# A change to a kernel

A Trainium2 kernel in Tile for eight cores. Each change is traced through the code before it is run; then its result is given, and at the end why.

## The inputs

From the reference program:

~~~python
D_MODEL = 1024
BATCH = 1
SEQ = 1024
DEPTH = 1
MEM_LEN = 256
HEAD_DIM = 64
NSA_HEADS = 8
NSA_GROUPS = 2
NSA_HPG = NSA_HEADS // NSA_GROUPS
NSA_WIDTH = NSA_HEADS * HEAD_DIM
KV_WIDTH = NSA_GROUPS * HEAD_DIM
CMP_BLOCK = 32
CMP_STRIDE = 16
CMP_HIDDEN = 256
SLC_BLOCK = 64
SLC_TOPK = 16
WINDOW = 512
NSA_Q_BLOCK = 64
FORCE = 1e6
CONV_WIDTH = 512
CONV_KSIZE = 31
MEM_HEADS = 4
MEM_HEAD_DIM = 128
MEM_WIDTH = MEM_HEADS * MEM_HEAD_DIM
N_BRANCH = 3
D_FF = -(-8 * D_MODEL // (3 * 256)) * 256
IN_COLS = NSA_WIDTH + 6 * KV_WIDTH + 3 * NSA_HEADS + 2 * CONV_WIDTH + MEM_WIDTH + N_BRANCH * D_MODEL
RMS_EPS = 1e-6
LN_EPS = 1e-5
kernel_name = "nsa_conformer_memxattn_gated_hybrid"
_drawn_inputs = setup_float32
def setup_float32(seed: int = 0) -> dict:
    key = jax.random.key(0)
    k = jax.random.split(key, 24)
    f32 = jnp.float32
    L = DEPTH
    def nrm(kk, shape, fan_in):
        return jax.random.normal(kk, shape, f32) * (fan_in ** -0.5)
    def gain(kk, shape):
        return 1.0 + 0.02 * jax.random.normal(kk, shape, f32)
    def small(kk, shape):
        return 0.01 * jax.random.normal(kk, shape, f32)
    return {
        "x": jax.random.normal(k[0], (BATCH, SEQ, D_MODEL), f32),
        "mem": jax.random.normal(k[1], (BATCH, MEM_LEN, D_MODEL), f32),
        "norm_mix": gain(k[2], (L, D_MODEL)),
        "w_in": nrm(k[3], (L, D_MODEL, IN_COLS), D_MODEL),
        "nsa_qk_norm": gain(k[4], (L, 4, HEAD_DIM)),
        "cmp_pos": 2.0 * small(k[5], (L, 2, CMP_BLOCK, HEAD_DIM)),
        "cmp_w1": nrm(k[6], (L, 2, CMP_BLOCK * HEAD_DIM, CMP_HIDDEN), CMP_BLOCK * HEAD_DIM),
        "cmp_w2": nrm(k[7], (L, 2, CMP_HIDDEN, HEAD_DIM), CMP_HIDDEN),
        "w_nsa_out": nrm(k[8], (L, NSA_WIDTH, D_MODEL), NSA_WIDTH),
        "conv_w": nrm(k[9], (L, CONV_KSIZE, 1, CONV_WIDTH), CONV_KSIZE),
        "conv_b": small(k[10], (L, CONV_WIDTH)),
        "conv_ln_g": gain(k[11], (L, CONV_WIDTH)),
        "conv_ln_b": small(k[12], (L, CONV_WIDTH)),
        "w_conv_out": nrm(k[13], (L, CONV_WIDTH, D_MODEL), CONV_WIDTH),
        "norm_mem": gain(k[14], (L, D_MODEL)),
        "w_mem_kv": nrm(k[15], (L, D_MODEL, 2 * MEM_WIDTH), D_MODEL),
        "mem_qk_norm": gain(k[16], (L, 2, MEM_HEAD_DIM)),
        "w_mem_out": nrm(k[17], (L, MEM_WIDTH, D_MODEL), MEM_WIDTH),
        "w_out": nrm(k[18], (L, D_MODEL, D_MODEL), D_MODEL),
        "norm_ffn": gain(k[19], (L, D_MODEL)),
        "w_gate": nrm(k[20], (L, D_MODEL, D_FF), D_MODEL),
        "w_up": nrm(k[21], (L, D_MODEL, D_FF), D_MODEL),
        "w_down": nrm(k[22], (L, D_FF, D_MODEL), D_FF),
    }
def setup_float32(seed=0):
    import zlib
    import numpy as np
    out = dict(_drawn_inputs(seed))
    spreads = {}
    factors = {'norm_mix': 6.408,
     'nsa_qk_norm': 8.0,
     'cmp_pos': 31.723,
     'conv_b': 39.999,
     'conv_ln_g': 32.906,
     'conv_ln_b': 182.206,
     'norm_mem': 8.0,
     'mem_qk_norm': 8.0,
     'norm_ffn': 14.336}
    for name, (base, spread) in spreads.items():
        noise = np.random.default_rng([zlib.crc32(name.encode()), seed]).standard_normal(out[name].shape)
        drawn = base * np.exp(spread * noise) if base else spread * noise
        out[name] = __import__('jax').numpy.asarray(drawn.astype(out[name].dtype))
    for name, factor in factors.items():
        out[name] = (out[name] * factor).astype(out[name].dtype)
    return out
def setup_inputs():
    return {k: jnp.asarray(v).astype(jnp.bfloat16) for k, v in setup_float32(0).items()}
~~~

## The kernel

This version passes the check below. Parts that the changes do not touch are left out, as marked.

~~~python
from contextlib import ExitStack
import concourse.bass as bass
from concourse import mybir
from concourse.masks import make_identity
BF = mybir.dt.bfloat16
F32 = mybir.dt.float32
I32 = mybir.dt.int32
AF = mybir.ActivationFunctionType
OP = mybir.AluOpType
AX = mybir.AxisListType
G = [list(range(8))]
NEG = -1.0e30
KB = 1024
# ... lines 14 to 22 left out
def kernel(tc, ins, outs):
    nc = tc.nc
    V, A, PL, PE, SY = nc.vector, nc.scalar, nc.gpsimd, nc.tensor, nc.sync
    x_d = ins["x"][0]
    w_in = ins["w_in"][0]
    out_d = outs[0][0]
    with tc.sbuf_pool(name="sb", bufs=1) as pool, tc.psum_pool(name="tp", bufs=2) as tpp, tc.psum_pool(name="mm", bufs=2) as mmp, tc.psum_pool(name="sp", bufs=2) as sp:
        def T(name, shape, dt, off):
            return pool.tile(shape, dt, name=name, offset=off)
# ... lines 32 to 34 left out
        def N(name, shape, dt):
            sz = 4 if dt == F32 else 2
            for s in shape[1:]:
                sz *= s
            sz = (sz + 31) // 32 * 32
            t = pool.tile(shape, dt, name=name, offset=cur[0])
            cur[0] += sz
            return t
        def tps():
            return tpp.tile([128, 1024], BF, name="tpsum", tag="tp")
        def mms():
            return mmp.tile([128, 512], F32, name="mmsum", tag="mm")
        def sps():
            return sp.tile([128, 1024], F32, name="ssum", tag="s")
        F0, F1, WBR = 0, 24 * KB, 48 * KB
        WOUT, F2, F3 = 72 * KB, 88 * KB, 108 * KB
        WDB = 128 * KB
# ... lines 52 to 60 left out
        hg = N("hg", [128, 256], F32)
        hg2 = N("hg2", [128, 256], F32)
        hgb = N("hgb", [128, 4, 64], BF)
# ... lines 64 to 70 left out
        qsq = N("qsq", [128, 8, 64], F32)
        qn = N("qn", [128, 8, 64], F32)
        qhl = N("qhl", [128, 8, 128], BF)
# ... lines 74 to 81 left out
        cth = N("cth", [64, 1024], BF)
        U = N("U", [128, 1056], BF)
        Dg = N("Dg", [128, 16, 64], BF)
        dmask = N("dmask", [128, 64], BF)
        cwb = N("cwb", [128, 16], BF)
        cbB = N("cbB", [128, 64], BF)
        cn = N("cn", [128, 8, 64], F32)
        csq = N("csq", [128, 8, 64], F32)
        cy = N("cy", [128, 8, 64], BF)
        czf = N("czf", [128, 1024], F32)
        cthf = N("cthf", [128, 1024], BF)
        st = N("st", [128, 16], F32)
        stA = N("stA", [128, 8, 16], F32)
        st2 = N("st2", [128, 16], F32)
        stv = N("stv", [128, 8], F32)
        str_ = N("str", [128, 8], F32)
        kvA = N("kvA", [128, 65, 16], BF)
        kcn = N("kcn", [64, 128], F32)
        kcs = N("kcs", [64, 64], F32)
        kcd = N("kcd", [64, 2, 64], BF)
# ... lines 102 to 110 left out
        memT = N("memT", [128, 8, 256], BF)
        wmkv = N("wmkv", [128, 8, 128], BF)
        kvf = N("kvf", [128, 2, 128], F32)
        kvq = N("kvq", [128, 2, 128], F32)
        kvs = N("kvs", [128, 256], BF)
        kvall = N("kvall", [128, 8, 256], BF)
        QMQ = cur[0]
        kmT = N("kmT", [128, 4, 256], BF)
        qm = N("qm", [128, 4, 128], F32)
        qmhl = N("qmhl", [128, 4, 2, 128], BF)
# ... lines 121 to 124 left out
        mqk = N("mqk", [128, 2, 128], BF)
        gsel = N("gsel", [128, 128], F32)
        Pc = N("Pc", [128, 512], BF)
        PcT = N("PcT", [128, 1024], BF)
        msm = N("msm", [128, 40], F32)
        kvB = N("kvB", [128, 64, 16], BF)
# ... lines 131 to 134 left out
        GMO = cur[0]
        gmo = N("gmo", [128, 8, 3, 128], BF)
        QT = cur[0]
        kvr = N("kvr", [128, 8, 512], BF)
        PB = cur[0]
        Pb = [N(f"P{i}", [128, 1024], BF) for i in range(3)]
        PTb = [N(f"PT{i}", [128, 1024], BF) for i in range(3)]
        osrc = N("osrc", [128, 8, 128], BF)
        orecv = N("orecv", [128, 8, 128], BF)
        omT = N("omT", [128, 4, 128], BF)
        m3 = N("m3", [128, 1024], F32)
# ... lines 146 to 155 left out
        gk = N("gk", [128, 3, 64], F32)
        stg = N("stg", [128, 128], BF)
        stT = N("stT", [128, 96], F32)
        kcT = N("kcT", [128, 64], BF)
        vcb = N("vcb", [64, 64], BF)
        gmask = N("gmask", [128, 1], F32)
# ... lines 162 to 168 stand in the diff
        assert cur[0] <= 212800, cur[0]
# ... lines 170 to 186 stand in the diff
        SYNC = mybir.DependencyInfo(mybir.DependencyClass.Sync, mybir.DependencyReason.DATA)
        pre = []
        def preload(dst, src):
            d = SY.dma_start(out=dst, in_=src)
            if len(pre) >= 3:
                tc.add_manual_dep(d.ins, pre[-3].ins.name, SYNC, reason="few loads in flight")
            pre.append(d)
            return d
        def wcols(c0, n):
            return w_in[:, bass.ds(c0, n)].rearrange("(c p) f -> p c f", p=128)
        SY.dma_start(out=xo[:], in_=x_d[bass.ds(pid * 128, 128), :])
        SY.dma_start(out=gB[:], in_=ins["norm_mix"][0:1, :].to_broadcast([128, 1024]))
        SY.dma_start(out=mo[:], in_=ins["mem"][0][bass.ds(pid * 32, 32), :])
        SY.dma_start(out=gmB[:], in_=ins["norm_mem"][0:1, :].to_broadcast([32, 1024]))
        SY.dma_start(out=qkn[:], in_=ins["nsa_qk_norm"][0:1].to_broadcast([128, 4, 64]))
        for c0 in range(0, 8, 4):
            SY.dma_start(out=wkv[:, c0:c0 + 4, :], in_=w_in[c0 * 128:(c0 + 4) * 128, 512:1280].rearrange("(c p) f -> p c f", p=128))
        SY.dma_start(out=wq[:, :, 0:64], in_=wcols(pid * 64, 64))
        SY.dma_start(out=wq[:, :, 64:67], in_=wcols(pid * 3 + 1280, 3))
# ... lines 206 to 208 left out
        PL.tensor_scalar(out=sm[:, 0:1], in0=sm[:, 0:1], scalar1=1.0 / 1024, scalar2=1e-6, op0=OP.mult, op1=OP.add)
        pow_(sm[:, 1:2], sm[:, 0:1], 1)
        tp = tps()
        for hf in range(2):
            sl = slice(hf * 512, (hf + 1) * 512)
# ... lines 214 to 220 left out
        with tc.collective(replica_groups=G, shared_outs=[xa[:]], sems=1) as cc:
            (r,) = cc.sems
            inc = cc.remote_dma_broadcast_einops(xa[:].rearrange("p r c f -> p r (c f)"), xsrc[:].rearrange("p c f -> p (c f)"), remote_sem=r, repeat="R p f -> S p R f")
            cc.wait_inc(r, inc, acquire=[xa[:]])
        PL.memset(mdiag[:], 0.0)
        PL.affine_select(out=mdiag[:], in_=mdiag[:], compare_op=OP.is_ge, fill=NEG, base=0, pattern=[[-1, 128]], channel_multiplier=1)
        PL.memset(mwin[:], 0.0)
        PL.affine_select(out=mwin[:], in_=mwin[:], compare_op=OP.is_gt, fill=NEG, base=0, pattern=[[1, 128]], channel_multiplier=-1)
        PL.memset(mcmp[:], 0.0)
        PL.affine_select(out=mcmp[:], in_=mcmp[:], compare_op=OP.is_ge, fill=NEG, base=-31, pattern=[[128, 8], [-16, 64]], channel_multiplier=1)
        PL.memset(gmask[:], 1.0)
        PL.affine_select(out=gmask[:], in_=gmask[:], compare_op=OP.is_ge, fill=0.0, base=-31, pattern=[[0, 1]], channel_multiplier=1)
# ... lines 233 to 238 left out
        V.scalar_tensor_tensor(out=mn[:], in0=mo[:], scalar=msm[0:32, 1:2], in1=gmB[:], op0=OP.mult, op1=OP.mult)
        tp = tps()
# ... lines 241 to 243 left out
        with tc.collective(replica_groups=G, shared_outs=[mall[:]], sems=1) as cc:
            (r,) = cc.sems
            inc = cc.remote_dma_broadcast_einops(mall[:], msrc[:], remote_sem=r, repeat="R p f -> S p R f")
            cc.wait_inc(r, inc, acquire=[mall[:]])
        gates = {}
        def early(dst, src, gate_=None):
            d = preload(dst, src)
            if gate_ is not None and gates.get(id(gate_), 0) < 3:
                gates[id(gate_)] = gates.get(id(gate_), 0) + 1
                tc.add_manual_dep(d.ins, gate_.ins.name, SYNC, reason="exchange first")
# ... lines 254 to 262 left out
        SY.dma_start(out=cbB[:], in_=ins["conv_b"][0:1, :].to_broadcast([128, 64]))
# ... lines 264 to 273 left out
        V.tensor_reduce(out=sm[:, 4:8], in_=ksq[:], axis=AX.X, op=OP.add)
# ... lines 275 to 283 left out
        tp = tps()
# ... lines 285 to 291 left out
        with tc.collective(replica_groups=G, shared_outs=[kvr[:]], sems=1) as cc:
            (r,) = cc.sems
            inc = cc.remote_dma_broadcast_einops(kvr[:], kvsrc[:], remote_sem=r, rearrange="R p S f -> S p R f")
            cc.wait_inc(r, inc, acquire=[kvr[:]])
# ... lines 296 to 299 left out
        for c0 in range(0, 8, 4):
# ... lines 301 to 303 left out
        ET = mybir.EngineType
        isk = msm[:, 16:17]
# ... lines 306 to 308 left out
        V.tensor_copy(isk, msm[:, bass.ds(pidV + 8, 1)])
        lnT, cw, posT = stT[:, 16:18], stT[:, 32:48], stT[:, 64:96]
        def gather(dst, src):
            with tc.collective(replica_groups=G, shared_outs=[dst], sems=1) as cc:
                (r,) = cc.sems
                inc = cc.remote_dma_broadcast_einops(dst, src, remote_sem=r, repeat="R p f -> S p R f")
                cc.wait_inc(r, inc, acquire=[dst])
        def exchange(dst, src, own):
            with tc.collective(replica_groups=G, shared_outs=[own], sems=1) as cc:
# ... lines 318 to 325 stand in the diff
                for c in range(8):
                    PE.matmul(psv[:, t, 0:67], lhsT=xa[:, t, c, :], rhs=wq[:, c, 0:67], start=(c == 0), stop=(c == 7))
            A.activation(qsq[:], psv[:, :, 0:64], AF.Square)
            A.activation(gate[:], psv[:, :, 64:67], AF.Tanh, scale=0.5)
            tp = tps()
# ... lines 331 to 337 stand in the diff
                ps = mms()
                for c in range(8):
# ... lines 340 to 351 stand in the diff
                A.copy(U[64:128, 29 + hf * 512:29 + (hf + 1) * 512], U[0:64, sl])
            tp = tps()
# ... lines 354 to 391 stand in the diff
            for hc in range(2):
                for j in range(32):
                    for kv in range(2):
                        p0 = 64 * kv
                        rhs = kvB[p0:p0 + 64, :, j] if j < 16 else kvA[p0:p0 + 64, 1:65, j - 16]
                        PE.matmul(hps[kv][:, hc * 64:(hc + 1) * 64], lhsT=w1[p0:p0 + 64, j, hc * 128:(hc + 1) * 128], rhs=rhs, start=(j == 0), stop=(j == 31))
        def comp1():
            hps = cst["hps"]
            for kv in range(2):
                V.tensor_copy(msm[:, 2 + 2 * kv:4 + 2 * kv], hps[kv][:, 63:128:64])
# ... lines 402 to 425 stand in the diff
        def gm_part(b, hf):
            ps = mms()
            for c in range(8):
                PE.matmul(ps[:], lhsT=wgm[:, c, b * 128:(b + 1) * 128], rhs=xa[:, hf * 4:hf * 4 + 4, c, :], start=(c == 0), stop=(c == 7))
            A.activation(gmT[:, hf * 4:(hf + 1) * 4, b, :], ps[:].rearrange("p (s f) -> p s f", s=4), AF.Tanh, scale=0.5)
        def gm_exchange():
            exchange(gmo[:].rearrange("p r b f -> p r (b f)"), gmT[:].rearrange("p s b f -> p s (b f)"), gmo[:])
        def memq1():
            ps = mms()
            for c in range(8):
                PE.matmul(ps[:], lhsT=xsrc[:, c, :], rhs=wqm[:, c, :], start=(c == 0), stop=(c == 7))
            qmq = T("qmq", [128, 4, 128], F32, QMQ)
            A.activation(qmq[:].rearrange("p a b -> p (a b)"), ps[:], AF.Square)
# ... lines 439 to 451 stand in the diff
                    PE.transpose(tp[:, (t * 2 + i) * 128:(t * 2 + i + 1) * 128], qmhl[:, t, i, :], ident[:])
            A.copy(qmT[:].rearrange("p a b f -> p (a b f)"), tp[:])
        def mem_k():
            tp = tps()
            for h_ in range(4):
                for i in range(2):
# ... lines 458 to 481 stand in the diff
            ust[u] = [s_, None]
            if u == "mem":
                for t in range(4):
                    for i in range(2):
                        PE.matmul(s_[:, t * 256:(t + 1) * 256], lhsT=qmT[:, t, i, :], rhs=kmT[:, t, :], start=(i == 0), stop=(i == 1))
                V.tensor_reduce(out=msm[:, 32:36], in_=s_[:].rearrange("p (t f) -> p t f", t=4), axis=AX.X, op=OP.max, negate=True)
                for t in range(4):
                    A.activation(Pm[:, t, :], s_[:, t * 256:(t + 1) * 256], AF.Exp, bias=msm[:, 32 + t:33 + t], accum_out=msm[:, 36 + t:37 + t])
# ... lines 490 to 504 left out
            while a < W:
                e = min(W, (a // 512 + 1) * 512)
                PE.matmul(s_[:, a:e], lhsT=qT[:, j * 128:(j + 1) * 128], rhs=kvr[:, lo + a // 128:lo + e // 128, k0:k0 + 128], start=True, stop=False, skip_group_check=True)
                a = e
            PE.matmul(s_[:, W - 128:W], lhsT=ident[:], rhs=mdiag[:], start=False, stop=True, skip_group_check=True)
            if br == 0 and j >= 4:
# ... lines 511 to 520 stand in the diff
            if u == "mem":
                for t in range(4):
                    for i in range(2):
                        PE.transpose(tp[:, (t * 2 + i) * 128:(t * 2 + i + 1) * 128], Pm[:, t, i * 128:(i + 1) * 128], ident[:])
                V.tensor_copy(PmT[:].rearrange("p a b f -> p (a b f)"), tp[:])
                return
            if u == "cmp":
                for j in range(8):
                    PE.transpose(tp[0:64, j * 128:(j + 1) * 128], Pc[:, j * 64:(j + 1) * 64], ident[:])
                A.copy(PcT[0:64, :], tp[0:64, :])
                return
            j, br = u
            lo = max(0, j - 4) if br == 0 else 0
            W = (j + 1 - lo) * 128
            n = ust[u][1]
            for k in range(W // 128):
                PE.transpose(tp[:, k * 128:(k + 1) * 128], Pb[n % 3][:, k * 128:(k + 1) * 128], ident[:])
            if br == 0:
# ... lines 539 to 544 stand in the diff
                for t in range(4):
                    for i in range(2):
                        PE.matmul(ps[:, t * 128:(t + 1) * 128], lhsT=PmT[:, t, i, :], rhs=kvall[:, 4 + t, i * 128:(i + 1) * 128], start=(i == 0), stop=(i == 1))
                V.reciprocal(msm[:, 36:40], msm[:, 36:40])
                V.tensor_tensor(out=omn[:], in0=ps[:].rearrange("p (t f) -> p t f", t=4), in1=msm[:, 36:40].unsqueeze(2).to_broadcast([128, 4, 128]), op=OP.mult)
                return
            if u == "cmp":
                for j in range(8):
                    PE.matmul(ps[:, j * 64:(j + 1) * 64], lhsT=PcT[0:63, j * 128:(j + 1) * 128], rhs=vcb[0:63, :], start=True, stop=True)
                V.reciprocal(sc[:, 0:8], den[:, 0:8])
                V.tensor_tensor(out=sc[:, 0:8], in0=sc[:, 0:8], in1=gate[:, :, 0], op=OP.mult)
                V.tensor_tensor(out=oc[:], in0=ps[:].rearrange("p (j f) -> p j f", j=8), in1=sc[:, 0:8].unsqueeze(2).to_broadcast([128, 8, 64]), op=OP.mult)
                return
            j, br = u
            lo = max(0, j - 4) if br == 0 else 0
            W = (j + 1 - lo) * 128
            n = ust[u][1]
            col = 8 + br * 8 + j
# ... lines 563 to 569 stand in the diff
                V.scalar_tensor_tensor(out=o1[:, j, :], in0=ps[:, 0:64], scalar=sc[:, col:col + 1], in1=o1[:, j, :], op0=OP.mult, op1=OP.add)
        def mem_o():
            tp = tps()
            for t in range(4):
                PE.transpose(tp[:, t * 128:(t + 1) * 128], omn[:, t, :], ident[:])
            A.copy(omT[:].rearrange("p a f -> p (a f)"), tp[:, 0:512])
        def out_part(j0, j1):
            V.tensor_tensor(out=onat[:, j0:j1], in0=o1[:, j0:j1], in1=oc[:, j0:j1], op=OP.add)
            tp = tps()
            for t in range(j0, j1):
# ... lines 580 to 614 stand in the diff
        def ffn_load(gi):
            f0, nf = FG[gi]
            g_ = T(f"wg{gi}", [128, 8, nf * 128], BF, foff[gi])
            u_ = T(f"wu{gi}", [128, 8, nf * 128], BF, foff[gi] + nf * 2048)
            for c0 in range(0, 8, 2):
# ... lines 620 to 663 stand in the diff
            preload(wdB[:, c0:c0 + 2, :], ins["w_down"][0][1536 + c0 * 128:1536 + (c0 + 2) * 128, :].rearrange("(c p) f -> p c f", p=128))
        for c0 in range(0, 12, 2):
            preload(wdA[:, c0:c0 + 2, :], ins["w_down"][0][c0 * 128:(c0 + 2) * 128, :].rearrange("(c p) f -> p c f", p=128))
        at(QT)
# ... lines 668 to 670 left out
        ob = N("ob", [128, 1024], BF)
# ... lines 672 to 674 left out
        for c in range(8):
            for hf in range(2):
                sl = slice(hf * 512, (hf + 1) * 512)
                PE.matmul(hps_[:, sl], lhsT=mT[:, c, :], rhs=wout[:, c, sl], start=(c == 0), stop=(c == 7))
        for hf in range(2):
            sl = slice(hf * 512, (hf + 1) * 512)
            V.scalar_tensor_tensor(out=h[:, sl], in0=hps_[:, sl], scalar=0.5, in1=xo[:, sl], op0=OP.mult, op1=OP.add)
            A.activation(junk2[:, sl], h[:, sl], AF.Square, accum_out=sm[:, 16 + hf:17 + hf])
        V.tensor_tensor(out=sm[:, 18:19], in0=sm[:, 16:17], in1=sm[:, 17:18], op=OP.add)
        V.tensor_scalar(out=sm[:, 18:19], in0=sm[:, 18:19], scalar1=1.0 / 1024, scalar2=1e-6, op0=OP.mult, op1=OP.add)
        pow_(sm[:, 19:20], sm[:, 18:19], 1)
        for hf in range(2):
            sl = slice(hf * 512, (hf + 1) * 512)
# ... lines 688 to 692 left out
        actT = T("actT", [128, 22, 128], BF, GMO)
# ... lines 694 to 701 left out
        for i0 in range(0, 22, 4):
            cs_ = chunks[i0:i0 + 4]
            w_ = len(cs_) * 128
            s_ = sps()
# ... lines 706 to 712 left out
            A.activation(th[:, 0:w_], s_[:, 0:w_], AF.Tanh, scale=0.5)
            V.scalar_tensor_tensor(out=gg[:, 0:w_], in0=th[:, 0:w_], scalar=1.0, in1=s_[:, 0:w_], op0=OP.add, op1=OP.mult)
            for i, (f, gi, k) in enumerate(cs_):
                V.tensor_tensor(out=actT[:, f, :], in0=gg[:, i * 128:(i + 1) * 128], in1=s_[:, 512 + i * 128:512 + (i + 1) * 128], op=OP.mult)
        order = [c[0] for c in chunks]
# ... lines 718 to 732 stand in the diff
~~~

## The check

Each version is built for the chip and then run in the instruction-level simulator with its race detector on. The run must end, and the outputs must be finite and agree with the reference within bounds. A version can fail by a data race, a semaphore race, a deadlock, NaN or inf, wrong values, a read of memory that it has not written, or a refusal by the build. The simulator fills memory that was never written with NaN and refuses most reads of bytes that still belong to an earlier tile. Tile gives a tile its slot at its first write; tiles of one tag take their slots in the order in which the code first writes them, while other ready work may be reordered; a deadlock over slots is found when the kernel is built.

## Change 1, to the kernel above

~~~diff
--- before.py
+++ after.py
@@ -162,7 +162,7 @@
         neghalf = N("neghalf", [128, 4], F32)
         gate = N("gate", [128, 8, 3], F32)
         sm = N("sm", [128, 32], F32)
-        nw = N("nw", [128, 3, 8], F32)
+        nw = N("nw", [128, 4, 8], F32)
         nmx = N("nmx", [128, 24], F32)
         den = N("den", [128, 24], F32)
         sc = N("sc", [128, 24], F32)
@@ -170,17 +170,41 @@
         def pow_(out, in_, n, np_=128):
             PL.tensor_tensor(out=out, in0=in_, in1=neghalf[0:np_, 0:n], op=OP.pow)
         ncount = [0]
-        def rsqrt(y, xx, scale, eps):
+        def rsqrt_steps(y, xx, scale, eps):
             n = y.shape[-1]
-            k = ncount[0] % 3
+            k = ncount[0] % 4
             ncount[0] += 1
             a = nw[0:y.shape[0], k, 0:n]
-            V.tensor_scalar(out=xx, in0=xx, scalar1=scale, scalar2=eps, op0=OP.mult, op1=OP.add)
-            V.tensor_scalar(out=y.bitcast(I32), in0=xx.bitcast(I32), scalar1=-0.5, scalar2=1597463007.0, op0=OP.mult, op1=OP.add)
+            steps = [
+                lambda: V.tensor_scalar(out=xx, in0=xx, scalar1=scale, scalar2=eps, op0=OP.mult, op1=OP.add),
+                lambda: V.tensor_scalar(out=y.bitcast(I32), in0=xx.bitcast(I32), scalar1=-0.5, scalar2=1597463007.0, op0=OP.mult, op1=OP.add),
+            ]
             for _ in range(2):
-                V.scalar_tensor_tensor(out=a, in0=y, scalar=-0.5, in1=xx, op0=OP.mult, op1=OP.mult)
-                V.tensor_tensor(out=a, in0=a, in1=y, op=OP.mult)
-                V.scalar_tensor_tensor(out=y, in0=a, scalar=1.5, in1=y, op0=OP.add, op1=OP.mult)
+                steps += [
+                    lambda: V.scalar_tensor_tensor(out=a, in0=y, scalar=-0.5, in1=xx, op0=OP.mult, op1=OP.mult),
+                    lambda: V.tensor_tensor(out=a, in0=a, in1=y, op=OP.mult),
+                    lambda: V.scalar_tensor_tensor(out=y, in0=a, scalar=1.5, in1=y, op0=OP.add, op1=OP.mult),
+                ]
+            return steps
+        def rsqrt(y, xx, scale, eps):
+            for f in rsqrt_steps(y, xx, scale, eps):
+                f()
+        pend = {"V": [], "A": []}
+        def tick(e, n=1):
+            while n and pend[e]:
+                f = pend[e].pop(0)
+                if not isinstance(f, str):
+                    f()
+                    n -= 1
+        def drip(e, tag, *steps):
+            for f in steps:
+                pend[e] += f if isinstance(f, list) else [f]
+            pend[e].append(tag)
+        def need(e, tag):
+            while tag in pend[e]:
+                f = pend[e].pop(0)
+                if not isinstance(f, str):
+                    f()
         V.memset(stg[:], 0.0)
         V.memset(neghalf[:], -0.5)
         pid = SY.partition_id()
@@ -318,8 +342,10 @@
                 (r,) = cc.sems
                 inc = cc.remote_dma_broadcast_einops(dst, src, remote_sem=r, rearrange="R p S f -> S p R f")
                 cc.wait_inc(r, inc, acquire=[own])
+        cst = {}
         def mix_front():
             V.tensor_copy(memT[:].rearrange("p c (r f) -> p c r f", r=8), mall[:].rearrange("p r (c f) -> p c r f", c=8))
+            V.scalar_tensor_tensor(out=gsel[:], in0=mqk[:, 0, :], scalar=float(128 ** -0.5), in1=mqk[:, 1, :], op0=OP.mult, op1=OP.mult)
             qp = sps()
             psv = qp[:].rearrange("p (t f) -> p t f", t=8)
             for t in range(8):
@@ -331,7 +357,19 @@
             PE.transpose(tp[:, 0:96], stg[0:96, :], ident[0:96, 0:96])
             V.tensor_copy(stT[:, 16:96], tp[:, 16:96])
             V.tensor_scalar(out=cwb[:], in0=cw, scalar1=0.5, scalar2=None, op0=OP.mult)
-            V.tensor_tensor(out=Dg[:], in0=dmask[:].unsqueeze(1).to_broadcast([128, 16, 64]), in1=cwb[:].unsqueeze(2).to_broadcast([128, 16, 64]), op=OP.mult)
+            PL.tensor_tensor(out=Dg[:], in0=dmask[:].unsqueeze(1).to_broadcast([128, 16, 64]), in1=cwb[:].unsqueeze(2).to_broadcast([128, 16, 64]), op=OP.mult)
+            V.tensor_reduce(out=sm[:, 12:20], in_=qsq[:], axis=AX.X, op=OP.add)
+            drip("V", "gsel",
+                 lambda: V.tensor_scalar(out=gsel[:], in0=gsel[:], scalar1=-1.0, scalar2=isk, op0=OP.add, op1=OP.mult),
+                 lambda: V.tensor_scalar(out=sm[:, 2:4], in0=lnT, scalar1=0.5, scalar2=None, op0=OP.mult),
+                 lambda: V.tensor_scalar(out=gsel[:], in0=gsel[:], scalar1=1.0, scalar2=None, op0=OP.add),
+                 lambda: V.tensor_scalar(out=gate[:], in0=gate[:], scalar1=1.0, scalar2=0.5, op0=OP.add, op1=OP.mult),
+                 lambda: V.tensor_copy(kvA[:, 64, :], posT[:, 16:32]),
+                 lambda: V.tensor_tensor(out=gate[:, 0, 0:1], in0=gate[:, 0, 0:1], in1=gmask[:], op=OP.mult),
+                 lambda: V.tensor_copy(kvB[:, 63, :], posT[:, 0:16]))
+            for f in rsqrt_steps(sm[:, 20:28], sm[:, 12:20], 1.0 / 64, 1e-6):
+                f()
+                tick("V")
             cv = []
             for hf in range(2):
                 sl = slice(hf * 512, (hf + 1) * 512)
@@ -340,12 +378,16 @@
                     PE.matmul(ps[:], lhsT=wcv[:, c, :], rhs=xa[:, hf * 4:hf * 4 + 4, c, :], start=(c == 0), stop=(c == 7))
                 A.activation(cth[:, sl], ps[64:128, :], AF.Tanh, scale=0.5)
                 cv.append(ps)
-                if hf == 0:
-                    V.tensor_reduce(out=sm[:, 12:20], in_=qsq[:], axis=AX.X, op=OP.add)
-                    rsqrt(sm[:, 20:28], sm[:, 12:20], 1.0 / 64, 1e-6)
-                    V.tensor_tensor(out=qn[:], in0=psv[:, :, 0:64], in1=sm[:, 20:28].unsqueeze(2).to_broadcast([128, 8, 64]), op=OP.mult)
-                    V.tensor_copy(qhl[:, :, 0:64], qn[:])
-                    V.tensor_tensor(out=qhl[:, :, 64:128], in0=qn[:], in1=qhl[:, :, 0:64], op=OP.subtract)
+            V.tensor_tensor(out=qn[:], in0=psv[:, :, 0:64], in1=sm[:, 20:28].unsqueeze(2).to_broadcast([128, 8, 64]), op=OP.mult)
+            V.tensor_copy(qhl[:, :, 0:64], qn[:])
+            V.tensor_tensor(out=qhl[:, :, 64:128], in0=qn[:], in1=qhl[:, :, 0:64], op=OP.subtract)
+            mk = sps()
+            for i in range(2):
+                for c in range(8):
+                    PE.matmul(mk[:, i * 128:(i + 1) * 128], lhsT=memT[:, c, i * 128:(i + 1) * 128], rhs=wmkv[:, c, :], start=(c == 0), stop=(c == 7))
+            A.copy(kvf[:].rearrange("p a b -> p (a b)"), mk[:, 0:256])
+            for i in range(2):
+                A.activation(kvq[:, i, :], kvf[:, i, :], AF.Square, accum_out=msm[:, 18 + i:19 + i])
             for hf in range(2):
                 sl = slice(30 + hf * 512, 30 + (hf + 1) * 512)
                 V.scalar_tensor_tensor(out=U[0:64, sl], in0=cth[:, hf * 512:(hf + 1) * 512], scalar=1.0, in1=cv[hf][0:64, :], op0=OP.add, op1=OP.mult)
@@ -354,38 +396,29 @@
             for t in range(8):
                 PE.transpose(tp[:, t * 128:(t + 1) * 128], qhl[:, t, :], ident[:])
             V.tensor_copy(qT[:], tp[:])
-            ps = mms()
-            for i in range(2):
-                for c in range(8):
-                    PE.matmul(ps[:, i * 128:(i + 1) * 128], lhsT=memT[:, c, i * 128:(i + 1) * 128], rhs=wmkv[:, c, :], start=(c == 0), stop=(c == 7))
-            A.copy(kvf[:].rearrange("p a b -> p (a b)"), ps[:, 0:256])
-            for i in range(2):
-                A.activation(kvq[:, i, :], ps[:, i * 128:(i + 1) * 128], AF.Square, accum_out=msm[:, 18 + i:19 + i])
-            V.scalar_tensor_tensor(out=gsel[:], in0=mqk[:, 0, :], scalar=float(128 ** -0.5), in1=mqk[:, 1, :], op0=OP.mult, op1=OP.mult)
-            V.tensor_scalar(out=gsel[:], in0=gsel[:], scalar1=-1.0, scalar2=isk, op0=OP.add, op1=OP.mult)
-            V.tensor_scalar(out=gsel[:], in0=gsel[:], scalar1=1.0, scalar2=None, op0=OP.add)
-            rsqrt(msm[:, 20:22], msm[:, 18:20], 1.0 / 128, 1e-6)
-            V.tensor_scalar(out=msm[:, 20:22], in0=msm[:, 20:22], scalar1=-1.0, scalar2=isk, op0=OP.add, op1=OP.mult)
-            V.tensor_scalar(out=msm[:, 20:22], in0=msm[:, 20:22], scalar1=1.0, scalar2=None, op0=OP.add)
-            for i in range(2):
-                V.scalar_tensor_tensor(out=kvs[:, i * 128:(i + 1) * 128], in0=kvf[:, i, :], scalar=msm[:, 20 + i:21 + i], in1=gsel[:], op0=OP.mult, op1=OP.mult)
+            V.tensor_copy(kvA[:, 0:64, :].rearrange("p (r a) b -> p r (a b)", r=8), kvr[:, :, 256:384])
+            V.tensor_copy(kvB[:, 0:63, :], kvA[:, 0:63, :])
+            drip("V", "memkv", rsqrt_steps(msm[:, 20:22], msm[:, 18:20], 1.0 / 128, 1e-6),
+                 lambda: V.tensor_scalar(out=msm[:, 20:22], in0=msm[:, 20:22], scalar1=-1.0, scalar2=isk, op0=OP.add, op1=OP.mult),
+                 lambda: V.tensor_scalar(out=msm[:, 20:22], in0=msm[:, 20:22], scalar1=1.0, scalar2=None, op0=OP.add),
+                 [(lambda i=i: V.scalar_tensor_tensor(out=kvs[:, i * 128:(i + 1) * 128], in0=kvf[:, i, :], scalar=msm[:, 20 + i:21 + i], in1=gsel[:], op0=OP.mult, op1=OP.mult)) for i in range(2)])
+        def mem_gather():
+            need("V", "memkv")
             gather(kvall[:], kvs[:])
+        def taps():
             cps = mms()
             for t in range(8):
                 for k in range(16):
                     PE.matmul(cps[:, t * 64:(t + 1) * 64], lhsT=U[:, t * 128 + 2 * k:t * 128 + 2 * k + 128], rhs=Dg[:, k, :], start=(k == 0), stop=(k == 15))
-            V.tensor_scalar(out=gate[:], in0=gate[:], scalar1=1.0, scalar2=0.5, op0=OP.add, op1=OP.mult)
-            V.tensor_tensor(out=gate[:, 0, 0:1], in0=gate[:, 0, 0:1], in1=gmask[:], op=OP.mult)
-            V.tensor_copy(kvA[:, 0:64, :].rearrange("p (r a) b -> p r (a b)", r=8), kvr[:, :, 256:384])
-            V.tensor_copy(kvA[:, 64, :], posT[:, 16:32])
-            V.tensor_copy(kvB[:, 63, :], posT[:, 0:16])
-            V.tensor_copy(kvB[:, 0:63, :], kvA[:, 0:63, :])
-            V.tensor_tensor(out=cn[:], in0=cps[:].rearrange("p (t f) -> p t f", t=8), in1=cbB[:].unsqueeze(1).to_broadcast([128, 8, 64]), op=OP.add)
+            cst["cps"] = cps
+        def conv_stats():
+            V.tensor_tensor(out=cn[:], in0=cst["cps"][:].rearrange("p (t f) -> p t f", t=8), in1=cbB[:].unsqueeze(1).to_broadcast([128, 8, 64]), op=OP.add)
+            A.activation(csq[:], cn[:], AF.Square)
             V.tensor_reduce(out=st[:, 0:8], in_=cn[:], axis=AX.X, op=OP.add)
-            A.activation(csq[:], cn[:], AF.Square)
-            V.tensor_reduce(out=st[:, 8:16], in_=csq[:], axis=AX.X, op=OP.add)
+            drip("V", "cstat", lambda: V.tensor_reduce(out=st[:, 8:16], in_=csq[:], axis=AX.X, op=OP.add))
+        def stat_gather():
+            need("V", "cstat")
             gather(stA[:], st[:])
-        cst = {}
         def comp0():
             cst["hps"] = [mms(), mms()]
             hps = cst["hps"]
@@ -402,24 +435,28 @@
             for kv in range(2):
                 V.tensor_tensor(out=hg[:, kv * 128:(kv + 1) * 128].rearrange("p (a b) -> p a b", a=2), in0=hps[kv][:, 0:128].rearrange("p (a b) -> p a b", a=2),
                                 in1=msm[:, 2 + 2 * kv:4 + 2 * kv].unsqueeze(2).to_broadcast([128, 2, 64]), op=OP.add)
-            V.tensor_tensor(out=hg2[:], in0=hg[:], in1=hg[:], op=OP.mult)
-            V.tensor_scalar(out=hg2[:], in0=hg2[:], scalar1=0.044715, scalar2=1.0, op0=OP.mult, op1=OP.add)
-            V.tensor_tensor(out=hg2[:], in0=hg2[:], in1=hg[:], op=OP.mult)
+            drip("V", "gelu",
+                 lambda: V.tensor_tensor(out=hg2[:], in0=hg[:], in1=hg[:], op=OP.mult),
+                 lambda: V.tensor_scalar(out=hg2[:], in0=hg2[:], scalar1=0.044715, scalar2=1.0, op0=OP.mult, op1=OP.add),
+                 lambda: V.tensor_tensor(out=hg2[:], in0=hg2[:], in1=hg[:], op=OP.mult))
+        def comp1b():
+            need("V", "gelu")
             A.activation(hg2[:], hg2[:], AF.Tanh, scale=0.7978845608028654)
+            drip("V", "hgb", lambda: V.scalar_tensor_tensor(out=hgb[:].rearrange("p a b -> p (a b)"), in0=hg2[:], scalar=1.0, in1=hg[:], op0=OP.add, op1=OP.mult))
         def comp2():
-            V.scalar_tensor_tensor(out=hgb[:].rearrange("p a b -> p (a b)"), in0=hg2[:], scalar=1.0, in1=hg[:], op0=OP.add, op1=OP.mult)
+            need("V", "hgb")
             kcp = mms()
             for kv in range(2):
                 for hc in range(2):
                     PE.matmul(kcp[0:64, kv * 64:(kv + 1) * 64], lhsT=hgb[:, kv * 2 + hc, :], rhs=w2[:, kv, hc, :], start=(hc == 0), stop=(hc == 1))
             A.activation(kcn[:], kcp[0:64, 0:128], AF.Copy, scale=0.5)
-            A.activation(kcs[:], kcp[0:64, 0:64], AF.Square, scale=0.5, accum_out=msm[0:64, 6:7])
-        def comp3():
-            rsqrt(msm[0:64, 7:8], msm[0:64, 6:7], 1.0 / 64, 1e-6)
-            V.tensor_copy(vcb[:], kcn[:, 64:128])
-            V.scalar_tensor_tensor(out=kcd[:], in0=kcn[:, 0:64].unsqueeze(1).to_broadcast([64, 2, 64]), scalar=msm[0:64, 7:8],
-                                   in1=gk[0:64, 0, :].unsqueeze(1).to_broadcast([64, 2, 64]), op0=OP.mult, op1=OP.mult)
+            A.activation(kcs[:], kcn[:, 0:64], AF.Square, accum_out=msm[0:64, 6:7])
+            drip("V", "kcd", rsqrt_steps(msm[0:64, 7:8], msm[0:64, 6:7], 1.0 / 64, 1e-6),
+                 lambda: V.tensor_copy(vcb[:], kcn[:, 64:128]),
+                 lambda: V.scalar_tensor_tensor(out=kcd[:], in0=kcn[:, 0:64].unsqueeze(1).to_broadcast([64, 2, 64]), scalar=msm[0:64, 7:8],
+                                                in1=gk[0:64, 0, :].unsqueeze(1).to_broadcast([64, 2, 64]), op0=OP.mult, op1=OP.mult))
         def comp4():
+            need("V", "kcd")
             tp = tps()
             PE.transpose(tp[:, 0:64], kcd[:].rearrange("p a f -> p (a f)"), ident[0:64, 0:64])
             A.copy(kcT[:], tp[:, 0:64])
@@ -439,13 +476,15 @@
             A.copy(qm[:].rearrange("p a b -> p (a b)"), ps[:])
             cst["qmq"] = qmq
         def memq2():
-            V.tensor_reduce(out=msm[:, 24:28], in_=cst["qmq"][:], axis=AX.X, op=OP.add)
-            rsqrt(msm[:, 28:32], msm[:, 24:28], 1.0 / 128, 1e-6)
             bc = msm[:, 28:32].unsqueeze(2).to_broadcast([128, 4, 128])
-            V.tensor_tensor(out=qm[:], in0=qm[:], in1=bc, op=OP.mult)
-            V.tensor_copy(qmhl[:, :, 0, :], qm[:])
-            V.tensor_tensor(out=qmhl[:, :, 1, :], in0=qm[:], in1=qmhl[:, :, 0, :], op=OP.subtract)
+            qmq = cst["qmq"]
+            drip("V", "memq", lambda: V.tensor_reduce(out=msm[:, 24:28], in_=qmq[:], axis=AX.X, op=OP.add),
+                 rsqrt_steps(msm[:, 28:32], msm[:, 24:28], 1.0 / 128, 1e-6),
+                 lambda: V.tensor_tensor(out=qm[:], in0=qm[:], in1=bc, op=OP.mult),
+                 lambda: V.tensor_copy(qmhl[:, :, 0, :], qm[:]),
+                 lambda: V.tensor_tensor(out=qmhl[:, :, 1, :], in0=qm[:], in1=qmhl[:, :, 0, :], op=OP.subtract))
         def memq3():
+            need("V", "memq")
             tp = tps()
             for t in range(4):
                 for i in range(2):
@@ -458,24 +497,46 @@
                     PE.transpose(tp[:, (h_ * 2 + i) * 128:(h_ * 2 + i + 1) * 128], kvall[:, h_, i * 128:(i + 1) * 128], ident[:])
             V.tensor_copy(kmT[:].rearrange("p a f -> p (a f)"), tp[:])
         def convln1():
-            V.tensor_reduce(out=st2[:], in_=stA[:].rearrange("p r s -> p s r"), axis=AX.X, op=OP.add)
-            V.tensor_scalar(out=st2[:], in0=st2[:], scalar1=1.0 / 512, scalar2=None, op0=OP.mult)
-            V.tensor_tensor(out=stv[:], in0=st2[:, 0:8], in1=st2[:, 0:8], op=OP.mult)
-            V.tensor_tensor(out=stv[:], in0=st2[:, 8:16], in1=stv[:], op=OP.subtract)
-            rsqrt(str_[:], stv[:], 1.0, 1e-5)
-            V.tensor_scalar(out=sm[:, 2:4], in0=lnT, scalar1=0.5, scalar2=None, op0=OP.mult)
-            V.scalar_tensor_tensor(out=st2[:, 8:16], in0=st2[:, 0:8], scalar=-1.0, in1=str_[:], op0=OP.mult, op1=OP.mult)
+            drip("V", "ln",
+                 lambda: V.tensor_reduce(out=st2[:], in_=stA[:].rearrange("p r s -> p s r"), axis=AX.X, op=OP.add),
+                 lambda: V.tensor_scalar(out=st2[:], in0=st2[:], scalar1=1.0 / 512, scalar2=None, op0=OP.mult),
+                 lambda: V.tensor_tensor(out=stv[:], in0=st2[:, 0:8], in1=st2[:, 0:8], op=OP.mult),
+                 lambda: V.tensor_tensor(out=stv[:], in0=st2[:, 8:16], in1=stv[:], op=OP.subtract),
+                 rsqrt_steps(str_[:], stv[:], 1.0, 1e-5),
+                 lambda: V.scalar_tensor_tensor(out=st2[:, 8:16], in0=st2[:, 0:8], scalar=-1.0, in1=str_[:], op0=OP.mult, op1=OP.mult))
         def convln2():
-            for t in range(8):
-                A.activation(cy[:, t, :], cn[:, t, :], AF.Identity, scale=str_[:, t:t + 1], bias=st2[:, 8 + t:9 + t])
+            need("V", "ln")
+            drip("A", "cy", [(lambda t=t: A.activation(cy[:, t, :], cn[:, t, :], AF.Identity, scale=str_[:, t:t + 1], bias=st2[:, 8 + t:9 + t])) for t in range(8)])
         def convln3():
+            need("A", "cy")
             tp = tps()
             for t in range(8):
                 PE.transpose(tp[64:128, t * 128:(t + 1) * 128], cy[:, t, :], ident[:])
             A.activation(czf[64:128, :], tp[64:128, :], AF.Identity, scale=sm[64:128, 2:3], bias=sm[64:128, 3:4])
-            A.activation(cthf[64:128, :], czf[64:128, :], AF.Tanh)
+            drip("A", "cth", [(lambda h_=h_: A.activation(cthf[64:128, h_ * 512:(h_ + 1) * 512], czf[64:128, h_ * 512:(h_ + 1) * 512], AF.Tanh)) for h_ in range(2)])
         def convln4():
-            V.scalar_tensor_tensor(out=osrc[64:128].rearrange("p s f -> p (s f)"), in0=cthf[64:128, :], scalar=1.0, in1=czf[64:128, :], op0=OP.add, op1=OP.mult)
+            need("A", "cth")
+            for h_ in range(2):
+                sl = slice(h_ * 512, (h_ + 1) * 512)
+                V.scalar_tensor_tensor(out=osrc[64:128].rearrange("p s f -> p (s f)")[:, sl], in0=cthf[64:128, sl], scalar=1.0, in1=czf[64:128, sl], op0=OP.add, op1=OP.mult)
+            exchange(orecv[64:128], osrc[64:128], orecv[64:128])
+        def conv_pack():
+            cpk = cst["cpk"]
+            A.copy(cpk[0:64], orecv[64:128, 0:8:2, :])
+            V.tensor_copy(cpk[64:128], orecv[64:128, 1:8:2, :])
+        def pre_merge(b, hf):
+            cpk, ctmp = cst["cpk"], cst["ctmp"]
+            wt, xt = (wmo, omT) if b == 2 else (wco, cpk)
+            ps = mms()
+            for f in range(4):
+                fs = slice((hf * 4 + f) * 128, (hf * 4 + f + 1) * 128)
+                for c in range(4):
+                    PE.matmul(ps[:, f * 128:(f + 1) * 128], lhsT=wt[:, c, fs], rhs=xt[:, c, :], start=(c == 0), stop=(c == 3))
+            sl = slice(hf * 512, (hf + 1) * 512)
+            dst = m3[:, sl] if b == 2 else ctmp[:, hf, :]
+            V.scalar_tensor_tensor(out=dst.rearrange("p (r f) -> p r f", r=4), in0=gmo[:, hf * 4:hf * 4 + 4, b, :], scalar=1.0, in1=ps[:].rearrange("p (r f) -> p r f", r=4), op0=OP.add, op1=OP.mult)
+            if b == 1:
+                V.tensor_tensor(out=m3[:, sl], in0=m3[:, sl], in1=ctmp[:, hf, :], op=OP.add)
         ust = {}
         def unit_a(u):
             s_ = sps()
@@ -511,10 +572,12 @@
                 PE.matmul(s_[:, 0:128], lhsT=ident[:], rhs=mwin[:], start=False, stop=True, skip_group_check=True)
             col = 8 + br * 8 + j
             V.tensor_reduce(out=nmx[:, col:col + 1], in_=s_[:, 0:W], axis=AX.X, op=OP.max, negate=True)
+            tick("V", 2)
             n = un[0]
             un[0] += 1
             ust[u][1] = n
             A.activation(Pb[n % 3][:, 0:W], s_[:, 0:W], AF.Exp, bias=nmx[:, col:col + 1], accum_out=den[:, col:col + 1])
+            tick("A", 3)
         un = [0]
         def unit_b(u):
             tp = tps()
@@ -539,6 +602,7 @@
                 A.copy(PTb[n % 3][:, 0:W], tp[:, 0:W])
             else:
                 V.tensor_copy(PTb[n % 3][:, 0:W], tp[:, 0:W])
+            tick("V", 1)
         def unit_c(u):
             ps = mms()
             if u == "mem":
@@ -563,7 +627,9 @@
             V.reciprocal(sc[:, col:col + 1], den[:, col:col + 1])
             for k in range(W // 128):
                 PE.matmul(ps[:, 0:64], lhsT=PTb[n % 3][:, k * 128:(k + 1) * 128], rhs=kvr[:, lo + k, 448 - br * 64:512 - br * 64], start=(k == 0), stop=(k == W // 128 - 1))
+            tick("V", 1)
             V.tensor_tensor(out=sc[:, col:col + 1], in0=sc[:, col:col + 1], in1=gate[:, j, 2 - br:3 - br], op=OP.mult)
+            tick("V", 2)
             if br == 0:
                 V.tensor_scalar(out=o1[:, j, :], in0=ps[:, 0:64], scalar1=sc[:, col:col + 1], scalar2=None, op0=OP.mult)
             else:
@@ -580,35 +646,6 @@
                 PE.transpose(tp[0:64, (t - j0) * 128:(t - j0 + 1) * 128], onat[:, t, :], ident[:])
             V.tensor_copy(osrc[0:64, j0:j1].rearrange("p s f -> p (s f)"), tp[0:64, 0:(j1 - j0) * 128])
         units = [(3, 0), (3, 1), (2, 0), (2, 1), (7, 0), (7, 1), (6, 0), (6, 1), "mem", (5, 0), (5, 1), "cmp", (4, 0), (4, 1), (1, 0), (1, 1), (0, 0), (0, 1)]
-        fill = {
-            0: [comp1],
-            1: [comp2],
-            2: [memq1],
-            3: [comp3, memq2],
-            4: [comp4, memq3, lambda: gm_part(2, 0)],
-            5: [mem_k, convln1],
-            6: [convln2, lambda: gm_part(2, 1)],
-            7: [convln3],
-            8: [lambda: gm_part(1, 0), convln4],
-            9: [lambda: gm_part(1, 1)],
-            10: [mem_o, lambda: gm_part(0, 0)],
-            11: [lambda: gm_part(0, 1), gm_exchange],
-            16: [lambda: out_part(2, 8)],
-        }
-        with tc.manual_schedule(engines={ET.PE, ET.DVE, ET.Activation}):
-            mix_front()
-            comp0()
-            unit_a(units[0])
-            unit_a(units[1])
-            for i, u in enumerate(units):
-                unit_b(u)
-                if i + 2 < len(units):
-                    unit_a(units[i + 2])
-                for f in fill.get(i, []):
-                    f()
-                unit_c(u)
-            out_part(0, 2)
-        exchange(orecv[:], osrc[:], orecv[:])
         FG = [(0, 6), (6, 6), (12, 5), (17, 5)]
         foff = [F0, F1, F2, F3]
         wg, wu = [None] * 4, [None] * 4
@@ -620,44 +657,74 @@
                 for t_, w_ in ((g_, "w_gate"), (u_, "w_up")):
                     preload(t_[:, c0:c0 + 2, :], ins[w_][0][c0 * 128:(c0 + 2) * 128, f0 * 128:(f0 + nf) * 128].rearrange("(c p) f -> p c f", p=128))
             wg[gi], wu[gi] = g_, u_
-        wout = T("wout", [128, 8, 1024], BF, WOUT)
+        def late_tiles():
+            cst["cpk"] = T("cpk", [128, 4, 128], BF, WDB)
+            cst["ctmp"] = T("ctmp", [128, 2, 512], F32, WDB + 1 * KB)
+        g = lambda b, hf: lambda: gm_part(b, hf)
+        p = lambda b, hf: lambda: pre_merge(b, hf)
+        fill = {
+            0: [mem_gather, comp0, conv_stats],
+            1: [comp1, memq1, stat_gather],
+            2: [memq2, comp1b, g(2, 0)],
+            3: [comp2, g(2, 1)],
+            4: [lambda: ffn_load(2), convln1, g(1, 0)],
+            5: [memq3, mem_k],
+            6: [comp4, convln2, g(1, 1)],
+            7: [g(0, 0)],
+            8: [convln3],
+            9: [g(0, 1)],
+            10: [late_tiles, gm_exchange, convln4, mem_o],
+            13: [p(2, 0)],
+            14: [p(2, 1)],
+            15: [conv_pack, lambda: out_part(4, 8)],
+            16: [p(1, 0), lambda: out_part(2, 4)],
+            17: [p(1, 1)],
+        }
+        wmo = T("wmo", [128, 4, 1024], BF, WOUT)
+        wco = T("wco", [128, 4, 1024], BF, WOUT + 8 * KB)
+        for c0 in range(0, 4, 2):
+            preload(wmo[:, c0:c0 + 2, :], ins["w_mem_out"][0][c0 * 128:(c0 + 2) * 128, :].rearrange("(c p) f -> p c f", p=128))
+        for c0 in range(0, 4, 2):
+            preload(wco[:, c0:c0 + 2, :], ins["w_conv_out"][0][c0 * 128:(c0 + 2) * 128, :].rearrange("(c p) f -> p c f", p=128))
+        with tc.manual_schedule(engines={ET.PE, ET.DVE, ET.Activation}):
+            mix_front()
+            ffn_load(3)
+            unit_a(units[0])
+            unit_a(units[1])
+            taps()
+            for i, u in enumerate(units):
+                unit_b(u)
+                if i + 2 < len(units):
+                    unit_a(units[i + 2])
+                for f in fill.get(i, []):
+                    f()
+                unit_c(u)
+            out_part(0, 2)
+        exchange(orecv[0:64], osrc[0:64], orecv[0:64])
+        wout = T("wout", [128, 8, 1024], BF, WBR)
+        wns = T("wns", [128, 4, 1024], BF, WBR + 16 * KB)
+        for c0 in range(0, 4, 2):
+            preload(wns[:, c0:c0 + 2, :], ins["w_nsa_out"][0][c0 * 128:(c0 + 2) * 128, :].rearrange("(c p) f -> p c f", p=128))
         for c0 in range(0, 8, 2):
             preload(wout[:, c0:c0 + 2, :], ins["w_out"][0][c0 * 128:(c0 + 2) * 128, :].rearrange("(c p) f -> p c f", p=128))
-        ffn_load(3)
-        ffn_load(2)
+        ffn_load(0)
+        ffn_load(1)
         gff = T("gff", [128, 1024], BF, XSRC)
         preload(gff[:], ins["norm_ffn"][0:1, :].to_broadcast([128, 1024]))
-        wncv = T("wncv", [128, 8, 1024], BF, WBR)
-        wmo = T("wmo", [128, 4, 1024], BF, WBR + 16 * KB)
-        for c0 in range(0, 4, 2):
-            preload(wmo[:, c0:c0 + 2, :], ins["w_mem_out"][0][c0 * 128:(c0 + 2) * 128, :].rearrange("(c p) f -> p c f", p=128))
-        for c0 in range(0, 8, 4):
-            preload(wncv[0:64, c0:c0 + 4], ins["w_nsa_out"][0][c0 * 64:(c0 + 4) * 64, :].rearrange("(c p) f -> p c f", p=64))
-            preload(wncv[64:128, c0:c0 + 4], ins["w_conv_out"][0][c0 * 64:(c0 + 4) * 64, :].rearrange("(c p) f -> p c f", p=64))
-        ffn_load(0)
-        ffn_load(1)
-        m1 = T("m1", [128, 1024], F32, PB)
-        m2 = T("m2", [128, 1024], F32, PB + 4096)
+        m2 = T("m2", [128, 1024], F32, PB)
         mT = T("mT", [128, 8, 128], BF, PB + 8192)
-        pm = sps()
-        for f in range(8):
-            for c in range(4):
-                PE.matmul(pm[:, f * 128:(f + 1) * 128], lhsT=wmo[:, c, f * 128:(f + 1) * 128], rhs=omT[:, c, :], start=(c == 0), stop=(c == 3))
-        V.scalar_tensor_tensor(out=m3[:].rearrange("p (r f) -> p r f", r=8), in0=gmo[:, :, 2, :], scalar=1.0, in1=pm[:].rearrange("p (r f) -> p r f", r=8), op0=OP.add, op1=OP.mult)
+        V.tensor_copy(orecv[64:128, 0:8:2, :], orecv[0:64, 1:8:2, :])
+        s_ = sps()
         for hf in range(2):
-            s_ = sps()
-            for f in range(4):
-                fs = slice((hf * 4 + f) * 128, (hf * 4 + f + 1) * 128)
-                for c in range(8):
-                    PE.matmul(s_[:, f * 128:(f + 1) * 128], lhsT=wncv[0:64, c, fs], rhs=orecv[0:64, c, :], start=(c == 0), stop=(c == 7))
-                    PE.matmul(s_[:, 512 + f * 128:512 + (f + 1) * 128], lhsT=wncv[64:128, c, fs], rhs=orecv[64:128, c, :], start=(c == 0), stop=(c == 7))
+            for f in range(hf * 4, hf * 4 + 4):
+                fs = slice(f * 128, (f + 1) * 128)
+                for c in range(4):
+                    PE.matmul(s_[:, fs], lhsT=wns[:, c, fs], rhs=orecv[:, 2 * c, :], start=(c == 0), stop=(c == 3))
             sl = slice(hf * 512, (hf + 1) * 512)
             r4 = slice(hf * 4, hf * 4 + 4)
             v4 = lambda ap: ap.rearrange("p (r f) -> p r f", r=4)
-            V.scalar_tensor_tensor(out=v4(m1[:, sl]), in0=gmo[:, r4, 1, :], scalar=1.0, in1=v4(s_[:, 512:1024]), op0=OP.add, op1=OP.mult)
-            V.scalar_tensor_tensor(out=v4(m2[:, sl]), in0=gmo[:, r4, 0, :], scalar=1.0, in1=v4(s_[:, 0:512]), op0=OP.add, op1=OP.mult)
-            V.tensor_tensor(out=m1[:, sl], in0=m1[:, sl], in1=m3[:, sl], op=OP.add)
-            V.tensor_tensor(out=mT[:, r4, :], in0=v4(m1[:, sl]), in1=v4(m2[:, sl]), op=OP.add)
+            V.scalar_tensor_tensor(out=v4(m2[:, sl]), in0=gmo[:, r4, 0, :], scalar=1.0, in1=v4(s_[:, sl]), op0=OP.add, op1=OP.mult)
+            V.tensor_tensor(out=mT[:, r4, :], in0=v4(m2[:, sl]), in1=v4(m3[:, sl]), op=OP.add)
         wdA = T("wdA", [128, 12, 1024], BF, WBR)
         wdB = T("wdB", [128, 10, 1024], BF, WDB)
         for c0 in range(0, 10, 2):
@@ -718,15 +785,20 @@
         oall = T("oall", [128, 8, 1024], BF, WOUT)
         NQ = 4
         QW = 1024 // NQ
-        for q in range(NQ):
-            sl = slice(q * QW, (q + 1) * QW)
-            ps = mms()
-            for i, f in enumerate(order):
-                wd_ = wdA[:, f, sl] if f < 12 else wdB[:, f - 12, sl]
-                PE.matmul(ps[:, 0:QW], lhsT=actT[:, f, :], rhs=wd_, start=(i == 0), stop=(i == 21))
-            V.scalar_tensor_tensor(out=ob[:, sl], in0=ps[:, 0:QW], scalar=0.5, in1=h[:, sl], op0=OP.mult, op1=OP.add)
-            with tc.collective(replica_groups=G, shared_outs=[oall[:, :, sl]], sems=1) as cc:
-                (r,) = cc.sems
-                inc = cc.remote_dma_broadcast_einops(oall[:, :, sl], ob[:, sl], remote_sem=r, repeat="R p f -> S p R f")
-                cc.wait_inc(r, inc, acquire=[oall[:, :, sl]])
-            SY.dma_start(out=out_d[:, sl].rearrange("(r p) f -> p r f", r=8), in_=oall[:, :, sl])
+        with tc.collective(replica_groups=G, shared_outs=[oall[:]], sems=NQ) as cc:
+            incs = []
+            def finish(q):
+                sl = slice(q * QW, (q + 1) * QW)
+                cc.wait_inc(cc.sems[q], incs[q], acquire=[oall[:, :, sl]])
+                SY.dma_start(out=out_d[:, sl].rearrange("(r p) f -> p r f", r=8), in_=oall[:, :, sl])
+            for q in range(NQ):
+                sl = slice(q * QW, (q + 1) * QW)
+                ps = mms()
+                for i, f in enumerate(order):
+                    wd_ = wdA[:, f, sl] if f < 12 else wdB[:, f - 12, sl]
+                    PE.matmul(ps[:, 0:QW], lhsT=actT[:, f, :], rhs=wd_, start=(i == 0), stop=(i == 21))
+                V.scalar_tensor_tensor(out=ob[:, sl], in0=ps[:, 0:QW], scalar=0.5, in1=h[:, sl], op0=OP.mult, op1=OP.add)
+                incs.append(cc.remote_dma_broadcast_einops(oall[:, :, sl], ob[:, sl], remote_sem=cc.sems[q], repeat="R p f -> S p R f"))
+                if q:
+                    finish(q - 1)
+            finish(NQ - 1)
~~~

### Trace

1. The hunks in order.
   - `nw` grows from 3 to 4 rows (96 to 128 bytes per partition).
   - `rsqrt` becomes `rsqrt_steps`, with queues `pend` and helpers `tick`, `drip` and `need`.
   - `mix_front` moves `gsel` and the q-norm earlier, puts `Dg` on the Pool engine, and puts the memory k/v product in `mk = sps()`. The gather, taps and statistics become `mem_gather`, `taps`, `conv_stats` and `stat_gather`.
   - `comp1` is split with `comp1b`. `comp2`, `memq2`, `convln1` to `convln4` queue their work. `conv_pack` and `pre_merge` are new.
   - `unit_a`, `unit_b` and `unit_c` gain ticks.
   - `fill` is rewritten. `comp0` moves from before the loop into `fill[0]`, and `comp1` from `fill[0]` to `fill[1]`. Weights move in WOUT, WBR and WDB.
   - The tail splits the exchange of `orecv` by partitions and merges with `wns`. The final broadcast uses one collective with four semaphores.

2. Helper queues. Could `need` lose a step? `drip` appends the steps, then the tag. `need` pops until `while tag in pend[e]` is false, so every step before the tag is emitted. `tick` discards a tag only after all steps ahead of it have been emitted. The loop closures in `rsqrt_steps` use only `a`, `y` and `xx`, which are fixed per call, and the comprehensions bind `i=i`, `t=t` and `h_=h_`. Nothing is lost.

3. `gsel` queue. Are the rows `kvA[:, 64, :]` and `kvB[:, 63, :]` written before `comp0`? The q-norm has 2 + 2*3 = 8 steps, with one `tick("V")` after each, and the queue holds 7 steps. All 7 are emitted inside `mix_front`. The bulk rows come from `V.tensor_copy(kvA[:, 0:64, :]...)` and the `kvB` copy at its end. Closed.

4. `nw` rotation. Interleaved chains can be open together, so the count matters. The q-norm chain completes in `mix_front`. The shared V queue is first-in first-out, so later chains run one after another. Four rows are enough.

5. `sps()` in `mix_front`. The pool has two slots. `qp` is one and `mk` the other. `unit_a(units[0])` needs the slot of `qp`, whose last reader is `V.tensor_tensor(out=qn[:], in0=psv[:, :, 0:64], ...)`, emitted earlier. The slot of `mk` is freed by `A.copy(kvf..., mk[:, 0:256])`, also earlier. No cycle arises.

6. `mms()`: the pool is `tc.psum_pool(name="mm", bufs=2)`, and every tile carries `tag="mm"`. The first trips, by hand:
   - `cv[0]` and `cv[1]` take both slots and are last read by the `U` products in `mix_front`.
   - `taps()` writes `cps` into a freed slot, say slot 0. Its only reader is the `cn` instruction in `conv_stats`.
   - In the loop at i = 0, `u = (3, 0)`: `unit_b(u)` uses the tp pool and `unit_a((2, 0))` uses the s pool.
   - `fill[0]` is `[mem_gather, comp0, conv_stats]`. `comp0` does `cst["hps"] = [mms(), mms()]`, and PE writes `hps[0]` (slot 1) and then `hps[1]`.

7. Does `hps[1]` already block for ever, since `conv_stats` stands after `comp0`? PE waits for `cps` to be released, by `V.tensor_tensor(out=cn[:], in0=cst["cps"]...)`. On the Vector engine the work before it is the `unit_b` copies, the reduce of `unit_a` and the ticks, together with the forced `memkv` steps. Those need PE results issued before `comp0` and Scalar results issued earlier. The `cn` add itself needs the tap matmuls and the load of `cbB`. So the Vector engine reaches it, slot 0 is released and `hps[1]` proceeds. This wait ends.

8. Next comes `unit_c((3, 0))`, still at i = 0, with `ps = mms()`. Which slot can it take? `hps[0]` holds slot 1 and `hps[1]` holds slot 0. Both are read only by `comp1`: `V.tensor_copy(msm[:, 2 + 2 * kv:4 + 2 * kv], hps[kv][:, 63:128:64])` and `V.tensor_tensor(out=hg[...], in0=hps[kv][:, 0:128]...)`. Nothing in `comp0` reads them. `comp1` is now in `fill[1]`, which runs at i = 1, after `unit_c(units[0])`. So `ps` is a third live tile on two slots.

9. Is this only a delay, as in step 7? The Vector instructions of `unit_c((3, 0))`, where br = 0, end with `V.tensor_scalar(out=o1[:, j, :], in0=ps[:, 0:64], ...)`. That reads `ps` and must wait for `PE.matmul(ps[:, 0:64], lhsT=PTb..., ...)`. The matmul cannot get a slot before `comp1` has read `hps[0]`. `comp1` is issued on the same Vector engine after that `tensor_scalar`. The loop stands under `tc.manual_schedule(engines={ET.PE, ET.DVE, ET.Activation})`, which names both engines, so their order is taken as written. The Trainium skill gives ScalarE, VectorE and GpSimdE strictly in-order queues, so the chip cannot lift the later reads ahead either.

10. The cycle is: PE matmul into `ps` → release of `hps[0]` → `comp1` on the Vector engine → the earlier `o1` write on the Vector engine → the PE matmul into `ps`. Could an unseen instruction free a slot? The bodies of `comp0` and `comp1`, and those lines of `unit_c`, are printed; the left-out lines lie elsewhere. Could a tick pull `comp1`'s reads forward? No: those reads are direct calls in `comp1`, and only the `gelu` steps after them are queued. Before the change, `comp0` stood before the loop and `comp1` was in `fill[0]`, ahead of `unit_c(units[0])`, so the Vector reads that release the `hps` tiles stood ahead of the `o1` write that waits for `ps`. The change removes that release point.

11. The other use of PSUM: `memq1` follows `comp1` in `fill[1]` and its `ps` is read by Scalar at once. `gm_part` and `pre_merge` each read their tile within the same call. These hold no slot across a `unit_c`.

12. Consumers in the later schedule: `memq3` and `mem_k` (i = 5) precede `unit_a("mem")` at i = 6. `comp4` (i = 6) precedes `unit_a("cmp")` at i = 9. `gm_exchange` (i = 10) precedes `pre_merge` at 13. `conv_pack` (i = 15) precedes `p(1, 0)` at 16, and `late_tiles` at 10 precedes both uses. These orders hold.

13. Placement: `wmo` and `wco` take 8 KiB each from 72 KiB, ending at 88 KiB where F2 starts. Group 3 takes 5*2048*2 = 20 KiB from 108, ending at WDB = 128 KiB. `wout` plus `wns` are 24 KiB in WBR, ending at 72 KiB. They do not overlap. The earlier tenants of these offsets are partly in left-out lines, so they are not judged.

14. Tail: the final collective has `sems=NQ`, and each quarter uses its own `cc.sems[q]`, so no increment can satisfy another quarter's wait. The new partition-shifting copies, such as `V.tensor_copy(orecv[64:128, 0:8:2, :], orecv[0:64, 1:8:2, :])`, have one SBUF input each. So they cannot be the first instruction of the two-input hang that the Trainium skill describes.

15. The fault met first is the slot cycle at i = 0, in steps 8 to 10. It depends on no timing: two slots, two `hps` tiles held until `comp1`, and an in-order Vector stream that must read the third tile first. The forecast is a deadlock over the `mm` slots, found when the kernel is built. The remaining doubt is whether the builder holds the Vector order exactly as written.

Verdict before the run: it deadlocks (chance of passing: 6 in 100).

### Result

The version deadlocked.

~~~text
concourse.bass_interp.DeadlockException: Deadlock detected!
Tile mmsum_835 (needed by I-837, InstMatmult from kernel.py::629) is waiting for a slot of tag 'mm' of pool 'mm' (bufs=2); all of that tag's slots are held by mmsum_702, mmsum_703.
If the tiles on a line above must be live at the same time, raise bufs= for their tag or give some of them another tag.
Core 0, ins I-838, InstMatmult from kernel.py::629 deadlocked waiting for instruction I-837, InstMatmult from kernel.py::629 to start in instruction I-838
Core 0, ins I-839, InstMatmult from kernel.py::629 deadlocked waiting for instruction I-838, InstMatmult from kernel.py::629 to start in instruction I-839
Core 0, ins I-843, InstTensorScalarPtr from kernel.py::634 deadlocked waiting for instruction I-840, InstMatmult from kernel.py::629 to complete in instruction I-843
Core 0, ins I-845, InstMatmult from kernel.py::600 deadlocked waiting for instruction I-840, InstMatmult from kernel.py::629 to start in instruction I-845
Core 0, ins I-846, InstMatmult from kernel.py::600 deadlocked waiting for instruction I-845, InstMatmult from kernel.py::600 to start in instruction I-846
Core 0, ins I-847, InstMatmult from kernel.py::600 deadlocked waiting for instruction I-845, InstMatmult from kernel.py::600 to start in instruction I-847
Core 0, ins I-848, InstMatmult from kernel.py::600 deadlocked waiting for instruction I-846, InstMatmult from concourse/kernels
~~~

## Trying a fix

Steps 8 to 10 found this fault: mmsum_702 and mmsum_703 are the two `hps` tiles, mmsum_835 is `ps` of the first `unit_c`. I-837 wants its slot; I-843, the Vector `o1` write, waits for matmul I-840. While both `hps` tiles use the two `mm` slots, `comp0` must stand beside `comp1`, with no `unit_c` between.

~~~diff
--- before.py
+++ after.py
@@ -664,6 +664,6 @@
         p = lambda b, hf: lambda: pre_merge(b, hf)
         fill = {
-            0: [mem_gather, comp0, conv_stats],
-            1: [comp1, memq1, stat_gather],
+            0: [mem_gather, conv_stats],
+            1: [comp0, comp1, memq1, stat_gather],
             2: [memq2, comp1b, g(2, 0)],
             3: [comp2, g(2, 1)],
~~~

At i = 0 only `cps` is live and `conv_stats` releases it. At i = 1 the two `hps` tiles follow the first `ps`, whose `o1` read is already issued, and `comp1` reads both before `memq1` and the next `unit_c`. `comp1b` at 2 still follows. The compression product merely comes later. Main doubt: placements whose earlier tenants are left out, or an exchange hidden behind the first fault. Chance of passing: 82 in 100.

The patched version passed the check.

The run confirms that the patched order frees the `mm` slots in time; the patched version was not run on a chip. The patch cures the fault and gives up the compression matmuls of trip 0 ahead of its `unit_c`. "`comp0` must stand beside `comp1`" is too strong: `comp1` at the end of `fill[0]`, after `conv_stats`, also breaks the cycle. "At i = 0 only `cps` is live" omits that trip's `ps`.

## Why change 1 failed

The deciding rule, that a tile waits until a slot of its tag is free, comes from the message; the written order of PE and Vector comes from `manual_schedule`. In the kernel before the change, `comp1` was in `fill[0]`, so the reads of both `hps` tiles stood ahead of the first `unit_c` in the written Vector order.

On a chip. The build stops while the instructions are being ordered, so no program exists and nothing reaches a chip.

The trace in hindsight. Steps 8 to 10 decided it, and the message confirms them. Step 7's claim that the wait of `hps[1]` on `cps` ends fits the result, since the blocked tile is the later one of `unit_c`. Three details are wrong, and none bears on the forecast: step 1 says that `convln4` queues work, though it calls `need` and then issues its instructions directly; step 1 also says that weights move in WDB, though the change places only `cpk` and `ctmp` there and leaves `wdB` where it was; and step 7 counts `unit_b` copies among the Vector work before the `cn` add, though at i = 0 br is 0 and `unit_b` copies with `A.copy` on the Scalar engine. The doubt left in step 15, whether the builder holds the Vector order as written, is settled by the reported deadlock. Step 13 left earlier tenants in left-out lines unjudged, and the pass of the patched version leaves no reported fault there.

To carry over. When a change moves a tile's first write or its last reader in a manually ordered schedule, count the live tiles of its tag at every allocation between the two, against `bufs`.
